# A change to a kernel

A Trainium2 kernel in raw Bass. Each change is traced through the code before it is run; then its result is given, and at the end why.

## The inputs

From the reference program:

~~~python
D_MODEL = 1024
BATCH = 1
SEQ = 256
DEPTH = 2
GRID_W = 64
CTX_LEN = 256
N_EVEN = (DEPTH + 1) // 2
N_ODD = DEPTH // 2
EPS = 1e-6
A_CH = D_MODEL // 2
CONV_K = 31
B_CH = D_MODEL // 2
B_HEADS = 8
B_HD = B_CH // B_HEADS
CHUNK = 128
IN_E = 2 * A_CH + 2 * B_CH
QK_NOPE = 128
QK_ROPE = 64
V_HD = 128
MLA_HEADS = D_MODEL // V_HD
Q_RANK = 384
KV_RANK = 256
IN_O = Q_RANK + KV_RANK + QK_ROPE
ROPE_AXIS = QK_ROPE // 2
ROPE_FREQS = ROPE_AXIS // 2
ROPE_BASE = 10000.0
Q_BLOCK = 128
ATTN_SCALE = (QK_NOPE + QK_ROPE) ** -0.5
D_FF = 2816
N_EXPERTS = 8
TOP_K = 2
D_EXPERT = 3584
DEPTH_2 = 1
HEAD_DIM = 64
ATTN_SCALE_2 = HEAD_DIM ** -0.5
SWA_HEADS = 8
SWA_KV_HEADS = 2
SWA_WINDOW = 128
SWA_Q = SWA_HEADS * HEAD_DIM
SWA_KV = SWA_KV_HEADS * HEAD_DIM
SSM_WIDTH = 512
SSM_GROUP = 16
SSM_GROUPS = SSM_WIDTH // SSM_GROUP
SSM_STATE = 64
DT_MIN = 0.001
DT_MAX = 0.1
MOBA_HEADS = 8
MOBA_KV_HEADS = 2
MOBA_BLOCK = 256
MOBA_TOPK = 3
MOBA_Q_CHUNK = 64
MOBA_Q = MOBA_HEADS * HEAD_DIM
def setup_inputs(seed=0):
    out = dict(first_inputs(seed))
    for name, value in second_inputs(seed + 1).items():
        if name != "x":
            out[name + "_2"] = value
    return out
def setup_inputs(seed=0):
    import zlib
    import numpy as np
    out = dict(_drawn_inputs(seed))
    spreads = {}
    factors = {'e_conv_b': 8.0,
     'e_ln_a_g': 7.093,
     'e_ln_a_b': 7.167,
     'e_ln_v_g': 8.0,
     'e_ln_v_b': 8.0,
     'e_b_s': 8.0,
     'o_g_q': 8.0,
     'o_g_kv': 8.0,
     'norm_mix_2': 5.911,
     'sinks_2': 77.425,
     'lam_re_2': 64.0,
     'lam_im_2': 37.52,
     'log_step_2': 39.384,
     'b_re_2': 52.28,
     'b_im_2': 53.024,
     'c_re_2': 52.872,
     'c_im_2': 51.68,
     'norm_ffn_2': 8.721,
     'norm_final_2': 22.541}
    for name, (base, spread) in spreads.items():
        noise = np.random.default_rng([zlib.crc32(name.encode()), seed]).standard_normal(out[name].shape)
        drawn = base * np.exp(spread * noise) if base else spread * noise
        out[name] = __import__('jax').numpy.asarray(drawn.astype(out[name].dtype))
    for name, factor in factors.items():
        out[name] = (out[name] * factor).astype(out[name].dtype)
    return out
~~~

## The kernel

This version passes the check below. Parts that the changes do not touch are left out, as marked.

~~~python
from contextlib import ExitStack
import numpy as np
import concourse.bass as bass
from concourse import mybir
F32 = mybir.dt.float32
F32R = mybir.dt.float32r
I32 = mybir.dt.int32
ALU = mybir.AluOpType
ACT = mybir.ActivationFunctionType
AX = mybir.AxisListType.X
P = 128
D = 1024
T = 256
KT = D // P
DEPTH = 2
EPS = 1e-6
CONV_K = 31
PAD = CONV_K // 2
# ... lines 19 to 22 left out
MLA_SCALE = (NOPE + ROPE) ** -0.5
# ... lines 24 to 34 left out
SSM_TILES = 16
SSM_L = 128
FF2 = 4096
# ... lines 38 to 54 stand in the diff
def parts(n):
    return 2 if n in TWO_PARTS else 1
def landed(n):
    return 16 * sum(parts(m) for m in range(n % RING, n + 1, RING))
QUARTER, SPLIT = SLOT // 4, 4
# ... lines 60 to 69 stand in the diff
FFN_FIRST = 2
def pair_used(p):
    return FU_PAIR * (p + 1) + SPLIT
def half_used(half):
    return FU_UP + FU_DOWN * (half + 1) + SPLIT
# ... lines 75 to 79 left out
def columns(sizes):
    at, out = 0, {}
# ... lines 82 to 95 left out
(N_MIX0, N_FFN0, N_MIX1, N_KV, N_Q, N_MOE, N_END1, N_MIX2, N_FFN2, N_END2) = range(10)
def tiles_before(n):
    return sum(kt for kt, _, _ in NORMS[:n])
def modulated_before(n):
    return sum(kt for kt, _, mod in NORMS[:n] if mod)
# ... lines 101 to 114 left out
def build(nc, A, out):
    with ExitStack() as ctx:
        def sb(name, *shape, dt=F32):
            return ctx.enter_context(nc.sbuf_tensor(name, list(shape), dt))
        def sem(name):
            return ctx.enter_context(nc.semaphore(name))
# ... lines 121 to 125 left out
        s_w2_in0 = sem("w2_in0")
        s_w2_in1 = sem("w2_in1")
        s_w2_in2 = sem("w2_in2")
# ... lines 129 to 140 stand in the diff
        s_mod_ready = sem("mod_ready")
        s_norm_sq = sem("norm_sq")
        s_norm_sum = sem("norm_sum")
        s_norm_std = sem("norm_std")
# ... lines 145 to 147 left out
        s_z_ready = sem("z_ready")
        s_sig_ready = sem("sig_ready")
        s_pad_zero = sem("pad_zero")
        s_a_ready = sem("a_ready")
        s_v_act = sem("v_act")
# ... lines 153 to 155 left out
        s_u_act = sem("u_act")
# ... lines 157 to 160 left out
        s_lna_mean = sem("lna_mean")
        s_lna_centered = sem("lna_centered")
        s_lna_sq = sem("lna_sq")
        s_lna_std = sem("lna_std")
# ... lines 165 to 256 left out
        w_in = [s_w_in0, s_w_in1, s_w_in2]
        w2_in = [s_w2_in0, s_w2_in1, s_w2_in2]
        psum = ctx.enter_context(nc.psum_tensor("psum", [P, 8, 512], F32))
        def bank(b):
            return psum[:, b, :]
        def bank2(b):
            return psum[:, b, :].rearrange("p (s t) -> p s t", s=2)
        ring = sb("ring", P, RING, SLOT)
        X = sb("X", P, 2, KT, T)
        H = sb("H", P, 2, KT, T)
        const = sb("const", P, N_CONST)
        param = sb("param", P, N_PARAM)
        ones = sb("ones", P, P)
# ... lines 270 to 278 stand in the diff
        def cn(name):
            a, b = CONST_COLS[name]
            return const[:, a:b]
        def pr(name):
            a, b = PARAM_COLS[name]
            return param[:, a:b]
        ident = cn("ident")
# ... lines 286 to 294 left out
        with nc.sbuf_tensor("region", [P, REGION], F32) as region:
            pass
        region_r = sb("region_r", P, REGION, dt=F32R)
        def reg(at, *shape):
            return placed(region, at, shape)
        def reg_r(at, *shape):
            return placed(region_r, at, shape)
        sq = reg(0, KT, 512)
        apad = reg(4096, 4, 2, T + 2 * PAD)
        cat = reg(6400, KT, 512)
        vln = reg(10496, 4, 512)
        sig = reg(12544, 4, 512)
        mixer_small = reg(14592, 2560)
        ln_v_g, ln_v_b = reg(14592, 512), reg(15104, 512)
# ... lines 309 to 315 stand in the diff
        g_hi, g_lo = reg_r(11264, SPLIT, 512), reg_r(13312, SPLIT, 512)
        fw_hi, fw_lo = reg_r(19456, SPLIT, 512), reg_r(21504, SPLIT, 512)
# ... lines 318 to 330 left out
        w_hi, w_lo = reg_r(13312, SPLIT, QUARTER), reg_r(17408, SPLIT, QUARTER)
# ... lines 332 to 382 left out
        def slot(n, k=KT, width=None):
            v = ring[:, n % RING, :]
            width = width or SLOT // k
            return v[:, 0:k * width].rearrange("p (k n) -> p k n", k=k)
        def cols(w, c, n, rows=None):
            w = w if rows is None else w[rows[0]:rows[1], :]
            return w[:, bass.ds(c, n)].rearrange("(k p) n -> p k n", p=P)
        @block.sync
        def _(sp):
# ... lines 392 to 430 stand in the diff
                    sp.wait_ge(s_ffn_lo, 8 * (q - RING + 1))
                up(CH_UP + q, 256 * q, A["e_ffn_w1"][0], A["e_ffn_w3"][0])
# ... lines 433 to 455 left out
            put_in(CH_WO + 1, slot(CH_WO + 1), cols(A["o_w_o"][0], 512, 512))
            def expert(e, it, first=False):
                for j in range(PER_EXPERT):
                    if first and j < RING:
# ... lines 460 to 470 stand in the diff
                expert(e, e)
            sp.wait_ge(s_items_ready, 2)
# ... lines 473 to 506 left out
            sp.dma_start(out, H[:, 0, :, :].rearrange("p k t -> p (k t)")).then_inc(s_out_stored, 16)
            sp.wait_ge(s_out_stored, 16)
        @block.tensor
        def _(pe):
            def group(dst, pairs, arriving=None):
                for i, (lhsT, rhs) in enumerate(pairs):
                    if arriving is not None:
                        pe.wait_ge(s_h_ready, tiles_before(arriving) + i + 1)
                    mm = pe.matmul(dst, lhsT, rhs, start=(i == 0), stop=(i == len(pairs) - 1))
                return mm
            def product(out, parts, start, stop):
                for n, (a_hi, a_lo, b_hi, b_lo) in enumerate(parts):
                    first, last = start and n == 0, stop and n == len(parts) - 1
# ... lines 520 to 523 left out
            def norm(n, squares):
                kt, sets, _ = NORMS[n]
                w = sets * T
                if n:
                    pe.wait_ge(s_norm_std, n)
                for k in range(kt):
                    pe.wait_ge(s_norm_sq, tiles_before(n) + k + 1)
                    mm = pe.matmul(bank(7)[:, 0:w], ones[:, :], squares[:, k, 0:w], start=(k == 0), stop=(k == kt - 1))
                mm.then_inc(s_norm_sum, 1)
            def h_tiles(n):
                pe.wait_ge(s_h_ready, tiles_before(n) + NORMS[n][0])
# ... lines 535 to 614 stand in the diff
                    pe.wait_ge(w_in[n % RING], landed(n))
                c = (i % 4) * P
                group(bank(i), [(slot(n)[:, k, c:c + P], cat[:, k, :]) for k in range(KT)]).then_inc(s_mix_ready, 1)
            pe.wait_ge(s_x_updated, X_MIX0)
            pe.sem_inc(s_ffn_used, SPLIT)
# ... lines 620 to 641 left out
            for half in range(2):
                pe.wait_ge(s_ffn_free, FT + 2 + half)
# ... lines 644 to 776 left out
            def expert(it):
                def turn(j):
                    pe.wait_ge(s_eh_ready, UPS * it + j + 3)
                    pe.wait_ge(s_he_ready, UPS * it + j + 1)
                    if j < 2:
                        pe.wait_ge(s_y_added, 4 * it + 3 + j)
                    for i in range(2):
                        mm = pe.transpose(psum[:, 4 + j % 2, i * P:(i + 1) * P], e_h[:, j % 2, i * P:(i + 1) * P], ident)
                    mm.then_inc(s_ht_ready, 1)
# ... lines 786 to 874 left out
            def scores(a):
                q, k, _, rows, g = head_parts(a)
# ... lines 877 to 887 left out
            def values(a):
                _, _, v, rows, g = head_parts(a)
# ... lines 890 to 980 left out
            pe.wait_ge(s_norm_std, N_FFN2 + 1)
# ... lines 982 to 995 left out
        def up_unit(c, u):
            k, at = 2 * (u % 4), P * (u // 4)
            return slot(CH_UP + c)[:, k:k + 2, :].rearrange("p k (w n) -> p k w n", w=2)[:, :, :, at:at + P]
        def down_unit(half, k):
            return slot(CH_DOWN + 3 * half + k // 8)[:, k % 8, :]
        def ff1_unit(c, u):
            k, at = 4 * (u % 2), T * (u // 2)
# ... lines 1003 to 1010 stand in the diff
        def _(act):
            def norm(n, src, squares, ready, dim, meanwhile=None):
# ... lines 1013 to 1020 left out
                act.wait_ge(s_norm_sum, n + 1)
                act.activation(rstd[:, n % 2, 0:w], bank(7)[:, 0:w], ACT.Sqrt, bias=EPS, scale=1.0 / dim).then_inc(s_norm_std, 1)
            def shift(n):
                kt, sets, _ = NORMS[n]
                layer, at = norm_place(n)
                for k in range(kt):
                    act.wait_ge(s_norm_scaled, modulated_before(n) + k + 1)
                    for s in range(sets):
                        a = act.activation(H[:, s, k, :], H[:, s, k, :], ACT.Identity, bias=mod[:, layer, at + k, s:s + 1])
                    a.then_inc(s_h_ready, 1)
            def updated(base):
                return lambda k: act.wait_ge(s_x_updated, base + k + 1)
            def turned_over(k):
# ... lines 1034 to 1042 stand in the diff
            act.wait_ge(s_ssm_theta2, 2)
# ... lines 1044 to 1086 stand in the diff
                               scale=pr("ln_a_g")[:, i:i + 1]).then_inc(s_cat_ready, 1)
            def ffn_hi(c, cs, u):
                act.wait_ge(s_ffn_used, 8 * c + u + 1)
                act.activation(fw_hi[:, u % SPLIT, :].rearrange("p (k w n) -> p k w n", k=2, w=2), up_unit(cs, u), ACT.Copy
                               ).then_inc(s_ffn_hi, 1)
            def ffn_first():
                act.wait_ge(w_in[CH_UP % RING], landed(CH_UP))
# ... lines 1094 to 1101 left out
            def ffn_silu(p, ps):
                act.wait_ge(s_ffn_used, pair_used(p))
                act.activation(ffn_s[:, ps % 3, :], bank(2 * (ps % 3)), ACT.Silu).then_inc(s_ffn_silu, 1)
# ... lines 1105 to 1109 left out
            for c in range(FFN_FIRST):
                act.wait_ge(w_in[(CH_UP + c) % RING], landed(CH_UP + c))
                ffn_up(c, c)
            with act.Fori(0, 3) as i:
                for q in range(3):
                    n = CH_UP + FFN_FIRST + q
                    act.wait_ge(w_in[n % RING], 32 * i + landed(n))
# ... lines 1117 to 1140 left out
            for h in range(MLA_HEADS):
                act.wait_ge(s_kn_ready, h + 1)
                act.activation(k_n[:, h, :, :], bank2(h % 4), ACT.Copy).then_inc(s_kn_sb, 1)
            for h in range(MLA_HEADS):
                act.wait_ge(s_q_ready, h + 1)
                act.activation(q_n[:, h, :], bank(h % 4)[:, 0:T], ACT.Copy)
                act.activation(q_r[0:64, h, :], bank(h % 4)[0:64, T:2 * T], ACT.Copy).then_inc(s_q_sb, 1)
            UNITS = 2 * MLA_HEADS
            for u in range(UNITS + 3):
                if u < UNITS:
# ... lines 1151 to 1153 left out
                    act.activation(probs[:, u % 3, :], bank(u % 3), ACT.Exp, bias=neg_max[:, u % 4:u % 4 + 1],
                                   scale=MLA_SCALE, accum_out=row_sum[:, u % 4:u % 4 + 1]).then_inc(s_exp_ready, 1)
# ... lines 1156 to 1162 left out
                if u >= 3 and (u - 3) % 2:
                    h = (u - 3) // 2
                    act.wait_ge(s_pv_ready, 2 * h + 2)
                    act.activation(o_T[:, h, :], bank(5 + h % 2)[:, 0:T], ACT.Copy).then_inc(s_o_sb, 1)
            norm(N_MOE, X, sq_moe, updated(X_FFN0), D)
            shift(N_MOE)
            for i in range(4):
                act.wait_ge(s_htok_t, i + 1)
                act.activation(h_hi[:, i // 2, 512 * (i % 2):512 * (i % 2) + 512], bank(1 + i), ACT.Copy).then_inc(s_htok_hi, 1)
            act.wait_ge(s_gap_ready, 1)
            act.activation(g2, gap, ACT.Exp).then_inc(s_gap_exp, 1)
            def tokens_hi(it):
                for b in range(2):
                    act.wait_ge(s_gather_ready, 2 * it + b + 1)
                    act.activation(x_hi[:, 4 * b:4 * b + 4, :].rearrange("p k s -> p (k s)"), bank(b), ACT.Copy).then_inc(s_xg_hi, 1)
            def expert(it):
# ... lines 1179 to 1187 stand in the diff
                        act.activation(putT, bank(6)[:, 0:T], ACT.Copy).then_inc(s_put_sb, 1)
                    if r == 3 and 1 <= j <= UPS:
                        act.activation(e_silu[:, (j - 1) % 2, :], bank((j - 1) % 2)[:, 0:256], ACT.Silu).then_inc(s_up_silu, 1)
                    if r == 3 and 2 <= j <= UPS + 1:
                        act.wait_ge(s_ht_ready, UPS * it + j - 1)
                        act.activation(he_hi[:, 2 * j - 4:2 * j - 2, :].rearrange("p k s -> p (k s)"),
                                       bank(4 + j % 2)[:, 0:256], ACT.Copy).then_inc(s_he_hi, 1)
                act.wait_ge(s_quarter_used, QUARTERS * (it + 1) + SPLIT)
                act.activation(ye[:, 0:512], bank(6), ACT.Copy).then_inc(s_ye_sb, 1)
# ... lines 1197 to 1203 left out
            norm(N_MIX2, X, sq_moe, lambda k: act.wait_ge(s_h_ready, tiles_before(N_END1) + k + 1), D)
# ... lines 1205 to 1214 left out
            def soft(a):
                act.wait_ge(s_am_ready, a + 1)
                for i, (lo, hi) in enumerate(((0, P), (P, 384))):
                    x = act.activation(p2[:, a % 2, lo:hi], p2[:, a % 2, lo:hi], ACT.Exp, bias=a_neg[:, a % 2, i:i + 1],
                                       scale=SCALE2, accum_out=a_sum[:, a % 2, i:i + 1])
# ... lines 1220 to 1284 left out
            def ff2(d, ds):
                for k in range(4):
# ... lines 1287 to 1291 left out
                    act.activation(f2_hi[:, k, :], ff2_unit(ds, k), ACT.Copy).then_inc(s_ff_hi, 1)
# ... lines 1293 to 1304 left out
        def _(dve):
            def norm(n, src, dst, g, signal):
                kt, sets, _ = NORMS[n]
                dve.wait_ge(s_norm_std, n + 1)
# ... lines 1309 to 1316 left out
            def modulated(n):
                layer, at = norm_place(n)
                norm(n, X, H, lambda k, s: gain[:, 2 * layer + at // 24, k, s:s + 1], s_norm_scaled)
            def column(name):
                return lambda k, s: pr(name)[:, k:k + 1]
            def add_gated(dst_tile, ready, count, b, layer, at, sets):
                dve.wait_ge(ready, count)
                for s in range(sets):
# ... lines 1325 to 1351 stand in the diff
            dve.tensor_tensor(sc[1], lr, sc[0], ALU.mult).then_inc(s_ssm_theta2, 1)
            dve.tensor_tensor(sc[4], li, sc[0], ALU.mult)
            dve.drain()
            magic = 1.5 * 2.0 ** 23
            dve.tensor_scalar(sc[5], sc[4], 1.0 / (2 * np.pi), magic, ALU.mult, ALU.add)
# ... lines 1357 to 1383 left out
            dve.tensor_tensor(sc[0], sc[0], sc[1], ALU.add)
            dve.tensor_tensor(sc[4], sc[4], sc[5], ALU.subtract)
# ... lines 1386 to 1405 stand in the diff
            dve.drain()
            for i in range(4):
# ... lines 1408 to 1412 left out
            for i in range(4):
                dve.tensor_scalar(vln[:, i, :], vln[:, i, :], v_mv[:, i, 0:1], v_rs[:, i:i + 1], ALU.subtract, ALU.mult)
            dve.drain()
            dve.wait_ge(s_mixer_in, 16)
# ... lines 1417 to 1444 stand in the diff
            dve.wait_ge(s_lna_std, 1)
            dve.reciprocal(rstd[:, 0, :], rstd[:, 0, :])
            dve.drain()
            for i in range(4):
                dve.tensor_tensor(cat[:, i, :], cat[:, i, :], rstd[:, 0, :], ALU.mult).then_inc(s_lna_scaled, 1)
            for i in range(KT):
                add_gated(i, s_mix_ready, i + 1, i, 0, 16, 2)
            def ffn_lo(c, cs, u):
                dve.wait_ge(s_ffn_hi, 8 * c + u + 1)
                hi, lo = (v[:, u % SPLIT, :].rearrange("p (k w n) -> p k w n", k=2, w=2) for v in (fw_hi, fw_lo))
                dve.tensor_tensor(lo, up_unit(cs, u), hi.bitcast(F32), ALU.subtract).then_inc(s_ffn_lo, 1)
# ... lines 1456 to 1607 left out
            def tokens_lo(it):
                for b in range(2):
                    k = slice(4 * b, 4 * b + 4)
                    dve.wait_ge(s_xg_hi, 2 * it + b + 1)
                    dve.tensor_tensor(x_lo[:, k, :].rearrange("p k s -> p (k s)"), bank(b),
                                      x_hi[:, k, :].rearrange("p k s -> p (k s)").bitcast(F32), ALU.subtract).then_inc(s_xg_ready, 1)
            def add_y(it, b):
# ... lines 1615 to 1617 left out
                dve.tensor_tensor(y, y, bank2(2 + b), ALU.add).then_inc(s_y_added, 1)
            def expert(it):
# ... lines 1620 to 1626 stand in the diff
                        dve.wait_ge(s_up_silu, UPS * it + i + 1)
                        dve.tensor_tensor(e_h[:, i % 2, :], e_silu[:, i % 2, :], bank(i % 2)[:, 256:512], ALU.mult
                                          ).then_inc(s_eh_ready, 1)
                    if r == 3 and 2 <= j <= UPS + 1:
                        k = slice(2 * j - 4, 2 * j - 2)
# ... lines 1632 to 1639 left out
                dve.wait_ge(s_quarter_used, QUARTERS * (it + 1) + SPLIT)
# ... lines 1641 to 1649 left out
            for i in range(KT):
                x = X[:, 0, i, :]
                dve.scalar_tensor_tensor(x, y_T[:, i, :], mod[:, 1, 40 + i, 0:1], x, ALU.mult, ALU.add).then_inc(s_x_updated, 1)
# ... lines 1653 to 1677 left out
            def state_scan(r, c):
                at = slice(c * SSM_L, (c + 1) * SSM_L)
# ... lines 1680 to 1804 left out
        def _(pool):
# ... lines 1806 to 1849 left out
            for half in range(2):
                rows = slice(64 * half, 64 * half + 64)
# ... lines 1852 to 1887 left out
def pack(v):
# ... lines 1889 to 1895 left out
    conv = np.asarray(v["e_conv_w"])[0].reshape(CONV_K, 4, P).transpose(2, 1, 0).reshape(P, 4 * CONV_K)
    step = np.repeat(np.asarray(v["log_step_2"])[0].reshape(16, 2).T, 64, axis=0)
    cols = {"c": c, "norm_g": tiles(v["norm_g"]), "b_ada": tiles(v["b_ada"]), "final_g": tiles(v["final_g"]),
            "norm_mix": tiles(v["norm_mix_2"]), "norm_ffn": tiles(v["norm_ffn_2"]), "norm_final": tiles(v["norm_final_2"]),
            "conv_b": tiles(v["e_conv_b"]), "ln_a_g": tiles(v["e_ln_a_g"]), "ln_a_b": tiles(v["e_ln_a_b"]),
# ... lines 1901 to 1910 left out
    mixer = np.concatenate(ln + [w_s, b_s], axis=1)
# ... lines 1912 to 1915 left out
def kernel(**inputs):
# ... lines 1917 to 1921 left out
    arrays, A = {}, {}
    for name, value in given.items():
        a = np.ascontiguousarray(value)
        arrays[f"in_{name}"] = a
        A[name] = nc.dram_tensor(f"in_{name}", a.shape, mybir.dt.from_np(a.dtype), kind="ExternalInput").ap()
# ... lines 1927 to 1930 left out
~~~

## The check

Each version is built for the chip and then run in the instruction-level simulator with its race detector on. The run must end, and the outputs must be finite and agree with the reference within bounds. A version can fail by a data race, a semaphore race, a deadlock, NaN or inf, wrong values, a read of memory that it has not written, or a refusal by the build. The simulator fills memory that was never written with NaN and refuses most reads of bytes that still belong to an earlier tile.

## Change 1, to the kernel above

~~~diff
--- before.py
+++ after.py
@@ -38,17 +38,20 @@
 SLOPES = 2.0 ** (-8.0 * np.arange(1, N_HEADS2 + 1) / N_HEADS2)
 RING = 3
 SLOT = 4096
-CH_ADA0, CH_Z, CH_ADA1, CH_OUT0 = 0, 12, 16, 28
-CH_UP, CH_DOWN, CH_KV, CH_Q, CH_UKV, CH_UQ, CH_WO = 30, 41, 47, 48, 49, 50, 52
-N_FIRST = 54
+N_ADA = 24
+CH_OUT0 = N_ADA
+CH_UP, CH_DOWN, CH_KV, CH_Q, CH_UKV, CH_UQ, CH_WO = 26, 37, 43, 44, 45, 46, 48
+N_FIRST = 50
 TWO_PARTS = range(CH_UP, CH_DOWN)
 UPS, DOWNS = D_EXPERT // 256, ET // 4
 PER_EXPERT = UPS + DOWNS
-ADA_BANKS = (0, 1, 3)
-ADA_SPLIT = 3
-ADA_USED0 = ADA_SPLIT + 4 * 12
-def ada_chunk_used(layer, j):
-    return ADA_USED0 + j + 1 if layer else ADA_SPLIT + 4 * (j + 1)
+ADA_BANKS = (4, 5, 6)
+ADA_FIRST = 4
+COL_GROUPS = 4
+Z_GROUPS = 16
+def ada_after(m):
+    return ADA_FIRST + m - 2 if m >= 2 else None
+Z_LAST_ADA = ada_after(Z_GROUPS - 1)
 C2_A, C2_B, C2_QA, C2_QM, C2_GATE, C2_SWA, C2_MOBA, C2_GLU, C2_SSM, C2_OUT, C2_FF1, C2_FF2 = (
     0, 1, 2, 3, 4, 10, 11, 12, 13, 14, 16, 24)
 N_SECOND = 32
@@ -60,10 +63,12 @@
 QUARTERS, UP_QUARTERS = 4 * PER_EXPERT, 4 * UPS
 def expert_landed(j):
     return 16 * sum(2 if m < UPS else 1 for m in range(j % RING, j + 1, RING))
-FIRST_TOTAL = [landed(N_FIRST - RING + s) for s in range(RING)]
+def expert_slot(j):
+    return (N_FIRST + j) % RING
+FIRST_TOTAL = [16 * sum(parts(m) for m in range(s, N_FIRST, RING)) for s in range(RING)]
 EXPERT_TOTAL = [expert_landed(PER_EXPERT - RING + s) for s in range(RING)]
 def expert_chunk_ready(it, j):
-    return FIRST_TOTAL[j % RING] + expert_landed(j) + it * EXPERT_TOTAL[j % RING]
+    return FIRST_TOTAL[expert_slot(j)] + expert_landed(j) + it * EXPERT_TOTAL[j % RING]
 FU_PAIR = 4
 FU_UP = FU_PAIR * FT
 FU_DOWN = FT
@@ -129,12 +134,13 @@
         s_mixer_in = sem("mixer_in")
         s_ssm_in = sem("ssm_in")
         s_ones_ready = sem("ones_ready")
+        s_gate_in = sem("gate_in")
+        s_val_in = sem("val_in")
+        s_v_in = sem("v_in")
+        s_u_in = sem("u_in")
+        s_silu_zero = sem("silu_zero")
         s_silu_c = sem("silu_c")
-        s_silu_hi = sem("silu_hi")
-        s_silu_lo = sem("silu_lo")
         s_ada_sel = sem("ada_sel")
-        s_ada_hi = sem("ada_hi")
-        s_ada_lo = sem("ada_lo")
         s_ada_used = sem("ada_used")
         s_ada_row = sem("ada_row")
         s_ada_cols = sem("ada_cols")
@@ -270,9 +276,8 @@
         mod = sb("mod", P, DEPTH, 48, 2)
         gain = sb("gain", P, 4, KT, 2)
         rstd = sb("rstd", P, 2, 512)
-        silu_c = sb("silu_c", P, KT, 2)
-        silu_r = sb("silu_r", P, KT, 4, dt=F32R)
-        ada_sel = sb("ada_sel", 4, 2)
+        silu_c = sb("silu_c", P, KT, 32)
+        ada_sel = sb("ada_sel", P, 2)
         small = sb("small", P, 400)
         def ctx_half(t):
             return t[:, 1].rearrange("p k t -> p (k t)").rearrange("p (i c) -> p i c", i=SSM_TILES)
@@ -309,7 +314,7 @@
         w_sT = reg(15616, B_HEADS, P)
         b_s = reg(16640, 4, P)
         ada_rows = reg(17152, RING, 512)
-        a_hi, a_lo = reg_r(18688, ADA_SPLIT, 1024), reg_r(21760, ADA_SPLIT, 1024)
+        z_gate, z_val, z_v, z_u = reg(0, KT, 512), reg(6400, KT, 512), reg(18688, KT, 512), reg(0, KT, 512)
         ffn_h = reg(0, FT, 512)
         sq_ffn = reg(0, KT, 512)
         f_hi, f_lo = reg_r(11264, 2, KT, T), reg_r(15360, 2, KT, T)
@@ -392,39 +397,32 @@
             sp.dma_start(const[:, :], A["const"]).then_inc(s_small_in, 16)
             sp.dma_start(param[:, :], A["param"]).then_inc(s_small_in, 16)
             sp.dma_start(X[:, :, :, :], A["x"].rearrange("p (s k t) -> p s k t", s=2, k=KT)).then_inc(s_x_in, 16)
-            sp.dma_start(mixer_small, A["mixer"]).then_inc(s_mixer_in, 16)
             def put_in(n, dst, src):
                 sp.dma_start(dst, src).then_inc(w_in[n % RING], 16)
             def ada(n, layer, c):
                 put_in(n, slot(n), cols(A["w_ada"][layer], c, 512))
-            for n in range(RING):
-                ada(n, 0, 512 * n)
-            with sp.Fori(1, 12 // RING) as i:
-                for q in range(RING):
-                    sp.wait_ge(s_ada_lo, 4 * (RING * i + q - RING + 1))
-                    ada(q, 0, 512 * (RING * i + q))
-            for q, c in enumerate((0, 512, 1536, 1024)):
-                if q < RING:
-                    sp.wait_ge(s_ada_lo, 4 * (CH_Z + q - RING + 1))
-                else:
-                    sp.wait_ge(s_z_ready, 4 * (q - RING + 1))
-                put_in(CH_Z + q, slot(CH_Z + q), cols(A["e_w_in"][0], c, 512))
-            for q in range(RING):
-                sp.wait_ge(s_z_ready, 4 * (q + 2))
-                ada(CH_ADA1 + q, 1, 512 * q)
-            with sp.Fori(1, 12 // RING) as i:
-                for q in range(RING):
-                    sp.wait_ge(s_ada_used, ada_chunk_used(1, RING * i + q - RING))
-                    ada(CH_ADA1 + q, 1, 512 * (RING * i + q))
+            for n in range(N_ADA):
+                if n == ADA_FIRST:
+                    sp.wait_ge(s_norm_sum, 1)
+                    sp.dma_start(z_gate, cols(A["e_w_in"][0], 512, 512)).then_inc(s_gate_in, 16)
+                    sp.dma_start(z_val, cols(A["e_w_in"][0], 0, 512)).then_inc(s_val_in, 16)
+                    sp.dma_start(z_v, cols(A["e_w_in"][0], 1536, 512)).then_inc(s_v_in, 16)
+                    sp.dma_start(mixer_small, A["mixer"]).then_inc(s_mixer_in, 16)
+                if n == ADA_FIRST + 7:
+                    sp.wait_ge(s_z_ready, 7)
+                    sp.dma_start(z_u, cols(A["e_w_in"][0], 1024, 512)).then_inc(s_u_in, 16)
+                if n >= RING:
+                    sp.wait_ge(s_ada_used, n - RING + 1)
+                ada(n, n // 12, 512 * (n % 12))
             for q in range(2):
-                sp.wait_ge(s_ada_used, ada_chunk_used(1, 12 - RING + q))
+                sp.wait_ge(s_ada_used, N_ADA - RING + q + 1)
                 put_in(CH_OUT0 + q, slot(CH_OUT0 + q), cols(A["e_w_out"][0], 512 * q, 512))
             def up(n, c, w1, w3):
                 put_in(n, slot(n)[:, :, 0:256], cols(w1, c, 256))
                 put_in(n, slot(n)[:, :, 256:512], cols(w3, c, 256))
             for q in range(D_FF // 256):
                 if q == 0:
-                    sp.wait_ge(s_ada_used, ada_chunk_used(1, 11))
+                    sp.wait_ge(s_ada_used, N_ADA)
                 elif q < RING:
                     sp.wait_ge(s_mix_ready, 4 * q)
                 else:
@@ -460,11 +458,12 @@
                         sp.wait_ge(*((s_q_ready, MLA_HEADS), (s_wo_ready, 4), (s_wo_ready, 8))[j])
                     else:
                         sp.wait_ge(s_split_lo, QUARTERS * it + 4 * (j - RING + 1))
+                    n = N_FIRST + j
                     if j < UPS:
-                        up(j, 256 * j, A["o_exp_w1"][0, e], A["o_exp_w3"][0, e])
+                        up(n, 256 * j, A["o_exp_w1"][0, e], A["o_exp_w3"][0, e])
                     else:
                         d = j - UPS
-                        put_in(j, slot(j, 4, D), A["o_exp_w2"][0, e, 512 * d:512 * d + 512, :].rearrange(
+                        put_in(n, slot(n, 4, D), A["o_exp_w2"][0, e, 512 * d:512 * d + 512, :].rearrange(
                             "(k p) n -> p k n", p=P))
             expert(0, 0, first=True)
             with sp.Fori(1, N_EXPERTS) as e:
@@ -535,80 +534,84 @@
             pe.wait_ge(s_small_in, 32)
             pe.wait_ge(s_ones_ready, 1)
             norm(N_MIX0, sq)
-            pe.sem_inc(s_ada_used, ADA_SPLIT)
-            def ada_three(layer, j, ready=None):
-                def turn(q):
-                    pe.wait_ge(s_ada_row, 12 * layer + j + q + 1)
-                    rows, sel = (2, ident[0:2, 0:2]) if layer else (4, ada_sel[:, :])
-                    for i in range(4):
-                        mm = pe.matmul(psum[:, 2, bass.ds(8 * (j + q) + 2 * i, 2)], ada_rows[0:rows, q, i * P:(i + 1) * P],
-                                       sel, start=True, stop=True)
-                    mm.then_inc(s_ada_cols, 1)
-                for q in range(RING):
-                    if layer:
-                        ready(q)
-                        group(psum[0:2, ADA_BANKS[q], :], [(silu_c[:, k, :], slot(CH_ADA1 + q)[:, k, :]) for k in range(KT)]
-                              ).then_inc(s_ada_used, 1)
-                    for u in range(0 if layer else 4):
-                        pe.wait_ge(s_ada_lo, 4 * (j + q) + u + 1)
-                        for k in range(2):
-                            for w in (a_hi, a_lo):
-                                mm = pe.matmul(psum[0:4, ADA_BANKS[q], :], silu_r[:, 2 * u + k, :],
-                                               w[:, (4 * q + u) % ADA_SPLIT, 512 * k:512 * k + 512],
-                                               start=(u == 0 and k == 0 and w is a_hi), stop=(u == 3 and k == 1 and w is a_lo))
-                        mm.then_inc(s_ada_used, 1)
-                    if q:
-                        turn(q - 1)
-                turn(RING - 1)
-            pe.wait_ge(s_silu_lo, 1)
+            def ada(c):
+                pe.wait_ge(w_in[c % RING], landed(c))
+                if c >= RING:
+                    pe.wait_ge(s_ada_row, c - RING + 1)
+                w, b = slot(c), ADA_BANKS[c % RING]
+                for k in range(KT):
+                    g = 32 * (k % COL_GROUPS)
+                    mm = pe.matmul(psum[g:g + 32, b, :], silu_c[:, k, :], w[:, k, :], start=(k < COL_GROUPS),
+                                   stop=(k >= KT - COL_GROUPS))
+                mm.then_inc(s_ada_used, 1)
+            def ada_turn(c):
+                pe.wait_ge(s_ada_row, c + 1)
+                at = 96 * (c // 12) + 8 * (c % 12)
+                for i in range(4):
+                    mm = pe.matmul(psum[:, 7, at + 2 * i:at + 2 * i + 2], ada_rows[:, c % RING, i * P:(i + 1) * P],
+                                   ada_sel[:, :], start=True, stop=True)
+                mm.then_inc(s_ada_cols, 1)
+            pe.wait_ge(s_silu_c, 1)
             pe.wait_ge(s_ada_sel, 1)
-            with pe.Fori(0, 12 // RING) as i:
-                ada_three(0, RING * i)
-            for c in range(2):
-                n = CH_Z + c
-                pe.wait_ge(w_in[n % RING], landed(n))
-                if c == 0:
-                    pe.wait_ge(s_mod_ready, 1)
+            pe.wait_ge(s_norm_std, 1)
+            for c in range(ADA_FIRST):
+                ada(c)
+                if c:
+                    ada_turn(c - 1)
+            ada_turn(ADA_FIRST - 1)
+            for m in range(Z_GROUPS):
+                i, part = m // 2 if m < 8 else m % 4, m % 2 if m < 8 else m // 4
+                if m < 8:
+                    if m < 2:
+                        pe.wait_ge(*((s_gate_in, 16), (s_val_in, 16))[m])
+                    if i >= 2:
+                        pe.wait_ge(s_a_ready, i - 1)
+                    w = z_val if part else z_gate
+                    group(bank2(2 * (i % 2) + part), [(w[:, k, i * P:(i + 1) * P], H[:, :, k, :]) for k in range(KT)],
+                          N_MIX0 if m == 0 else None).then_inc(s_z_ready, 1)
+                elif part == 2:
+                    if i == 0:
+                        pe.wait_ge(s_v_in, 16)
+                    pe.wait_ge(s_a_ready, 3 + i // 2)
+                    group(bank(i), [(H[:, i // 2, k, (i % 2) * P:(i % 2 + 1) * P], z_v[:, k, :]) for k in range(KT)]
+                          ).then_inc(s_z_ready, 1)
                 else:
-                    pe.wait_ge(s_norm_std, 1)
-                for i in range(4):
-                    group(bank2(4 * c + i), [(slot(n)[:, k, i * P:(i + 1) * P], H[:, :, k, :]) for k in range(KT)],
-                          None if c or i else N_MIX0).then_inc(s_z_ready, 1)
-            n = CH_Z + 2
-            pe.wait_ge(w_in[n % RING], landed(n))
-            for t in range(4):
-                pe.wait_ge(s_sig_ready, t + 1)
-                group(bank(4 + t), [(H[:, t // 2, k, (t % 2) * P:(t % 2 + 1) * P], slot(n)[:, k, :]) for k in range(KT)]
-                      ).then_inc(s_z_ready, 1)
-            n = CH_Z + 3
-            pe.wait_ge(w_in[n % RING], landed(n))
-            for i in range(4):
-                pe.wait_ge(s_a_ready, i + 1)
-                group(bank2(i), [(slot(n)[:, k, i * P:(i + 1) * P], H[:, :, k, :]) for k in range(KT)]
-                      ).then_inc(s_z_ready, 1)
+                    if i == 0:
+                        pe.wait_ge(s_u_in, 16)
+                    pe.wait_ge(s_v_act, i + 1)
+                    group(bank2(i), [(z_u[:, k, i * P:(i + 1) * P], H[:, :, k, :]) for k in range(KT)]
+                          ).then_inc(s_z_ready, 1)
+                if ada_after(m) is not None:
+                    ada(ada_after(m))
+                    if m > 2:
+                        ada_turn(ada_after(m) - 1)
+            ada_turn(Z_LAST_ADA)
             pe.wait_ge(s_mixer_in, 16)
             pe.wait_ge(s_v_ln, 4)
             for j in range(4):
+                pe.wait_ge(s_u_act, j + 1)
                 for half in range(2):
                     h = 2 * j + half
                     for t in range(4):
-                        mm = pe.matmul(psum[64 * half:64 * half + 64, 4 + j, t * P:(t + 1) * P],
+                        mm = pe.matmul(psum[64 * half:64 * half + 64, j, t * P:(t + 1) * P],
                                        vln[:, t, h * 64:h * 64 + 64], w_sT[:, h, :], start=True, stop=True)
                 mm.then_inc(s_sgu_ready, 1)
-            pe.wait_ge(s_u_act, 4)
-            with pe.Fori(0, 12 // RING) as i:
-                ada_three(1, RING * i, lambda q: pe.wait_ge(w_in[(CH_ADA1 + q) % RING], 16 * i + landed(CH_ADA1 + q)))
+            for c in range(Z_LAST_ADA + 1, N_ADA):
+                ada(c)
+                if c > Z_LAST_ADA + 1:
+                    ada_turn(c - 1)
+            ada_turn(N_ADA - 1)
             for i in range(4):
                 pe.wait_ge(s_conv_ready, i + 1)
-                mm = pe.matmul(bank(0), ones[:, :], cat[:, i, :], start=(i == 0), stop=(i == 3))
+                mm = pe.matmul(bank(4), ones[:, :], cat[:, i, :], start=(i == 0), stop=(i == 3))
             mm.then_inc(s_lna_sum, 1)
             for i in range(4):
                 pe.wait_ge(s_lna_sq, i + 1)
-                mm = pe.matmul(bank(3), ones[:, :], sq[:, i, :], start=(i == 0), stop=(i == 3))
+                mm = pe.matmul(bank(5), ones[:, :], sq[:, i, :], start=(i == 0), stop=(i == 3))
             mm.then_inc(s_lna_sum, 1)
             pe.wait_ge(s_bo_ready, 4)
             pe.wait_ge(s_cat_ready, 4)
-            pe.wait_ge(s_mod_ready, 2)
+            pe.wait_ge(s_mod_ready, 3)
             for i in range(8):
                 n = CH_OUT0 + i // 4
                 if i % 4 == 0:
@@ -1003,8 +1006,6 @@
             return slot(C2_FF1 + c)[:, k:k + 4, at:at + T]
         def ff2_unit(d, k):
             return slot(C2_FF2 + d, 4, D)[:, k, :]
-        def ada_unit(q, u):
-            return ring[:, q, 1024 * u:1024 * u + 1024]
         def norm_place(n):
             return {N_MIX0: (0, 0), N_FFN0: (0, 24), N_MIX1: (1, 0), N_MOE: (1, 24)}[n]
         @block.scalar
@@ -1034,9 +1035,8 @@
                 if k == 0:
                     act.drain()
             act.wait_ge(s_small_in, 32)
-            act.activation(silu_c[:, :, :].rearrange("p k s -> p (k s)"), pr("c"), ACT.Silu).then_inc(s_silu_c, 1)
-            act.drain()
-            act.activation(silu_r[:, :, 0:2], silu_c[:, :, :], ACT.Copy).then_inc(s_silu_hi, 1)
+            act.wait_ge(s_silu_zero, 1)
+            act.activation(silu_c[:, :, 0:2], pr("c").rearrange("p (k s) -> p k s", k=KT), ACT.Silu).then_inc(s_silu_c, 1)
             act.activation(scr[:, 0, :], pr("log_step"), ACT.Exp).then_inc(s_ssm_theta, 1)
             act.wait_ge(s_ssm_theta2, 1)
             act.activation(mag, scr[:, 1, :], ACT.Exp).then_inc(s_ssm_sin, 1)
@@ -1044,43 +1044,38 @@
             act.activation(sin1, scr[:, 2, :], ACT.Sin)
             act.activation(scr[:, 3, :], scr[:, 2, :], ACT.Sin, scale=0.5).then_inc(s_ssm_sin, 1)
             norm(N_MIX0, X, sq, lambda k: act.wait_ge(s_x_in, 16), D)
-            def ada_row(layer, j, q):
-                rows = slice(0, 2 if layer else 4)
-                act.wait_ge(s_ada_used, ada_chunk_used(layer, j + q))
-                act.activation(ada_rows[rows, q, :], psum[rows, ADA_BANKS[q], :], ACT.Copy).then_inc(s_ada_row, 1)
-            def ada_three(j, ready):
-                for q in range(RING):
-                    ready(q)
-                    for u in range(4):
-                        act.wait_ge(s_ada_used, 4 * (j + q) + u + 1)
-                        act.activation(a_hi[:, (4 * q + u) % ADA_SPLIT, :], ada_unit(q, u), ACT.Copy).then_inc(s_ada_hi, 1)
-                        if q and u == 1:
-                            ada_row(0, j, q - 1)
-                ada_row(0, j, RING - 1)
-            with act.Fori(0, 12 // RING) as i:
-                ada_three(RING * i, lambda q: act.wait_ge(w_in[q], 16 * i + 16))
+            def ada_row(c):
+                act.wait_ge(s_ada_used, c + 1)
+                if c >= RING:
+                    act.wait_ge(s_ada_cols, c - RING + 1)
+                act.activation(ada_rows[:, c % RING, :], bank(ADA_BANKS[c % RING]), ACT.Copy).then_inc(s_ada_row, 1)
+            for c in range(ADA_FIRST):
+                ada_row(c)
             shift(N_MIX0)
-            for i in range(4):
-                act.wait_ge(s_z_ready, 5 + i)
-                act.activation(sig[:, i, :], bank(4 + i), ACT.Sigmoid).then_inc(s_sig_ready, 1)
-            for i in range(4):
-                act.wait_ge(s_z_ready, 9 + i)
-                act.activation(vln[:, i, :], bank(4 + i), ACT.Gelu_apprx_tanh).then_inc(s_v_act, 1)
+            for m in range(Z_GROUPS):
+                i = m // 2 if m < 8 else m % 4
+                if m < 8 and m % 2 == 0:
+                    act.wait_ge(s_z_ready, m + 1)
+                    act.activation(sig[:, i, :], bank(2 * (i % 2)), ACT.Sigmoid).then_inc(s_sig_ready, 1)
+                elif 8 <= m < 12:
+                    act.wait_ge(s_z_ready, m + 1)
+                    act.activation(vln[:, i, :], bank(i), ACT.Gelu_apprx_tanh).then_inc(s_v_act, 1)
+                elif m >= 12:
+                    act.wait_ge(s_z_ready, m + 1)
+                    act.activation(cat[:, 4 + i, :], bank(i), ACT.Gelu_apprx_tanh).then_inc(s_u_act, 1)
+                if ada_after(m) is not None:
+                    ada_row(ada_after(m))
             act.wait_ge(s_v_var, 1)
             act.activation(v_rs, v_mv[:, :, 1], ACT.Sqrt, bias=EPS).then_inc(s_v_std, 1)
-            for i in range(4):
-                act.wait_ge(s_z_ready, 13 + i)
-                act.activation(cat[:, 4 + i, :], bank(i), ACT.Gelu_apprx_tanh).then_inc(s_u_act, 1)
-            with act.Fori(0, 12 // RING) as i:
-                for q in range(RING):
-                    ada_row(1, RING * i, q)
+            for c in range(Z_LAST_ADA + 1, N_ADA):
+                ada_row(c)
             act.wait_ge(s_lna_sum, 1)
-            act.activation(rstd[:, 1, :], bank(0), ACT.Copy, scale=1.0 / 512).then_inc(s_lna_mean, 1)
+            act.activation(rstd[:, 1, :], bank(4), ACT.Copy, scale=1.0 / 512).then_inc(s_lna_mean, 1)
             for i in range(4):
                 act.wait_ge(s_lna_centered, i + 1)
                 act.activation(sq[:, i, :], cat[:, i, :], ACT.Square).then_inc(s_lna_sq, 1)
             act.wait_ge(s_lna_sum, 2)
-            act.activation(rstd[:, 0, :], bank(3), ACT.Sqrt, bias=EPS, scale=1.0 / 512).then_inc(s_lna_std, 1)
+            act.activation(rstd[:, 0, :], bank(5), ACT.Sqrt, bias=EPS, scale=1.0 / 512).then_inc(s_lna_std, 1)
             for i in range(4):
                 act.wait_ge(s_lna_scaled, i + 1)
                 act.activation(cat[:, i, :], cat[:, i, :], ACT.Silu, bias=pr("ln_a_b")[:, i:i + 1],
@@ -1179,9 +1174,9 @@
                 for q in range(QUARTERS):
                     j, r = divmod(q, 4)
                     if r == 0:
-                        act.wait_ge(w_in[j % RING], expert_chunk_ready(it, j))
+                        act.wait_ge(w_in[expert_slot(j)], expert_chunk_ready(it, j))
                     act.wait_ge(s_quarter_used, QUARTERS * it + q + 1)
-                    act.activation(w_hi[:, q % SPLIT, :], ring[:, j % RING, r * QUARTER:(r + 1) * QUARTER], ACT.Copy
+                    act.activation(w_hi[:, q % SPLIT, :], ring[:, expert_slot(j), r * QUARTER:(r + 1) * QUARTER], ACT.Copy
                                    ).then_inc(s_split_hi, 1)
                     if q == 5:
                         act.wait_ge(s_put_turned, it + 1)
@@ -1325,27 +1320,29 @@
                     x = X[:, s, dst_tile, :]
                     i = dve.scalar_tensor_tensor(x, bank2(b)[:, s, :], mod[:, layer, at + dst_tile, s:s + 1], x, ALU.mult, ALU.add)
                 i.then_inc(s_x_updated, 1)
-            def modulation(layer):
-                dve.wait_ge(s_ada_cols, 12 * (layer + 1))
-                b = pr("b_ada")[:, 48 * layer:48 * layer + 48]
-                dve.tensor_tensor(mod[:, layer, :, :], psum[:, 2, 0:96].rearrange("p (v s) -> p v s", s=2),
-                                  b.unsqueeze(2).broadcast_to([P, 48, 2]), ALU.add).then_inc(s_mod_ready, 1)
-                dve.drain()
-                for w in range(2):
+            def modulation(layer, first, last, gains):
+                dve.wait_ge(s_ada_cols, 12 * layer + last // 4)
+                b = pr("b_ada")[:, 48 * layer + first:48 * layer + last]
+                at = 96 * layer
+                dve.tensor_tensor(mod[:, layer, first:last, :],
+                                  psum[:, 7, at + 2 * first:at + 2 * last].rearrange("p (v s) -> p v s", s=2),
+                                  b.unsqueeze(2).broadcast_to([P, last - first, 2]), ALU.add).then_inc(s_mod_ready, 1)
+                dve.drain()
+                for w in gains:
                     i = 2 * layer + w
                     g = pr("norm_g")[:, 8 * i:8 * i + 8]
                     dve.scalar_tensor_tensor(gain[:, i, :, :], mod[:, layer, 24 * w + 8:24 * w + 16, :], 1.0,
                                              g.unsqueeze(2).broadcast_to([P, KT, 2]), ALU.add, ALU.mult)
                 dve.drain()
+            dve.memset(silu_c[:, :, :], 0.0).then_inc(s_silu_zero, 1)
             dve.memset(ones[:, :], 1.0).then_inc(s_ones_ready, 1)
             dve.sem_inc(s_ffn_free, 3)
             dve.sem_inc(s_eh_ready, 2)
             dve.sem_inc(s_he_ready, 2)
             dve.sem_inc(s_ff1_free, 3)
             dve.wait_ge(s_small_in, 32)
-            dve.tensor_tensor(ada_sel[:, :], ident[0:4, 0:2], ident[0:4, 2:4], ALU.add).then_inc(s_ada_sel, 1)
-            dve.wait_ge(s_silu_hi, 1)
-            dve.tensor_tensor(silu_r[:, :, 2:4], silu_c[:, :, :], silu_r[:, :, 0:2].bitcast(F32), ALU.subtract).then_inc(s_silu_lo, 1)
+            dve.tensor_reduce(ada_sel[:, :], ident.rearrange("p (g c) -> p c g", g=COL_GROUPS)[:, 0:2, :], AX, ALU.add
+                              ).then_inc(s_ada_sel, 1)
             lr, li = pr("lam_re"), pr("lam_im")
             sc = [scr[:, i, :] for i in range(10)]
             dve.wait_ge(s_ssm_theta, 1)
@@ -1386,20 +1383,26 @@
             dve.drain()
             dve.tensor_tensor(f_re, sc[0], sc[8], ALU.mult)
             dve.tensor_tensor(f_im, sc[4], sc[8], ALU.mult).then_inc(s_ssm_f, 1)
-            with dve.Fori(0, 12 // RING) as i:
-                for q in range(RING):
-                    for u in range(4):
-                        dve.wait_ge(s_ada_hi, 4 * (RING * i + q) + u + 1)
-                        b = (4 * q + u) % ADA_SPLIT
-                        dve.tensor_tensor(a_lo[:, b, :], ada_unit(q, u), a_hi[:, b, :].bitcast(F32), ALU.subtract
-                                          ).then_inc(s_ada_lo, 1)
-            modulation(0)
+            modulation(0, 0, 16, (0,))
             modulated(N_MIX0)
             dve.wait_ge(s_pad_zero, 1)
             for i in range(4):
                 dve.wait_ge(s_sig_ready, i + 1)
-                dve.tensor_tensor(apad[:, i, :, PAD:PAD + T], bank2(i), sig[:, i, :].rearrange("p (s t) -> p s t", s=2),
+                dve.wait_ge(s_z_ready, 2 * i + 2)
+                dve.tensor_tensor(apad[:, i, :, PAD:PAD + T], bank2(2 * (i % 2) + 1), sig[:, i, :].rearrange("p (s t) -> p s t", s=2),
                                   ALU.mult).then_inc(s_a_ready, 1)
+            taps = pr("conv_w").rearrange("p (i k) -> p i k", i=4)
+            conv = [cat[:, i, :].rearrange("p (s t) -> p s t", s=2) for i in range(4)]
+            for i in range(4):
+                dve.tensor_scalar(conv[i], apad[:, i, :, 0:T], taps[:, i, 0:1], pr("conv_b")[:, i:i + 1], ALU.mult, ALU.add)
+            dve.drain()
+            def conv_taps(first, last):
+                with dve.Fori(first, last) as k:
+                    for i in range(4):
+                        dve.scalar_tensor_tensor(conv[i], apad[:, i, :, bass.ds(k, T)], taps[:, i, bass.ds(k, 1)], conv[i],
+                                                 ALU.mult, ALU.add)
+                    dve.drain()
+            conv_taps(1, CONV_K // 2 + 1)
             for i in range(4):
                 dve.wait_ge(s_v_act, i + 1)
                 dve.bn_stats(v_stats[:, i, :], vln[:, i, :])
@@ -1417,28 +1420,20 @@
             dve.tensor_tensor(vln, vln, ln_v_g.unsqueeze(1).broadcast_to([P, 4, 512]), ALU.mult)
             dve.drain()
             dve.tensor_tensor(vln, vln, ln_v_b.unsqueeze(1).broadcast_to([P, 4, 512]), ALU.add).then_inc(s_v_ln, 4)
-            taps = pr("conv_w").rearrange("p (i k) -> p i k", i=4)
-            conv = [cat[:, i, :].rearrange("p (s t) -> p s t", s=2) for i in range(4)]
-            for i in range(4):
-                dve.tensor_scalar(conv[i], apad[:, i, :, 0:T], taps[:, i, 0:1], pr("conv_b")[:, i:i + 1], ALU.mult, ALU.add)
-            dve.drain()
-            with dve.Fori(1, CONV_K - 1) as k:
-                for i in range(4):
-                    dve.scalar_tensor_tensor(conv[i], apad[:, i, :, bass.ds(k, T)], taps[:, i, bass.ds(k, 1)], conv[i],
-                                             ALU.mult, ALU.add)
-                dve.drain()
+            conv_taps(CONV_K // 2 + 1, CONV_K - 1)
             for i in range(4):
                 dve.scalar_tensor_tensor(conv[i], apad[:, i, :, CONV_K - 1:CONV_K - 1 + T], taps[:, i, CONV_K - 1:CONV_K],
                                          conv[i], ALU.mult, ALU.add).then_inc(s_conv_ready, 1)
             dve.wait_ge(s_u_act, 4)
             for j in range(4):
                 dve.wait_ge(s_sgu_ready, j + 1)
-                dve.tensor_tensor(sig[:, j, :].rearrange("p (n t) -> p n t", n=4), bank(4 + j).rearrange("p (n t) -> p n t", n=4),
+                dve.tensor_tensor(sig[:, j, :].rearrange("p (n t) -> p n t", n=4), bank(j).rearrange("p (n t) -> p n t", n=4),
                                   b_s[:, j, :].unsqueeze(1).broadcast_to([P, 4, P]), ALU.add)
             dve.drain()
             for j in range(4):
                 dve.tensor_tensor(cat[:, 4 + j, :], cat[:, 4 + j, :], sig[:, j, :], ALU.mult).then_inc(s_bo_ready, 1)
-            modulation(1)
+            modulation(0, 16, 48, (1,))
+            modulation(1, 0, 48, (0, 1))
             dve.wait_ge(s_lna_mean, 1)
             for i in range(4):
                 dve.tensor_tensor(cat[:, i, :], cat[:, i, :], rstd[:, 1, :], ALU.subtract).then_inc(s_lna_centered, 1)
@@ -1620,7 +1615,7 @@
                 for q in range(QUARTERS):
                     j, r = divmod(q, 4)
                     dve.wait_ge(s_split_hi, QUARTERS * it + q + 1)
-                    dve.tensor_tensor(w_lo[:, q % SPLIT, :], ring[:, j % RING, r * QUARTER:(r + 1) * QUARTER],
+                    dve.tensor_tensor(w_lo[:, q % SPLIT, :], ring[:, expert_slot(j), r * QUARTER:(r + 1) * QUARTER],
                                       w_hi[:, q % SPLIT, :].bitcast(F32), ALU.subtract).then_inc(s_split_lo, 1)
                     if r == 3 and 1 <= j <= UPS:
                         i = j - 1
~~~

### Trace

1. Hunks in order.
 - Constants: 24 ada chunks come first, CH_OUT0=24, CH_UP=26, N_FIRST=50, ADA_BANKS (4,5,6), Z_GROUPS=16.
 - Expert slots: `expert_slot(j)` and new FIRST_TOTAL.
 - Semaphores: gate/val/v/u_in and silu_zero added, hi/lo ones removed.
 - Buffers: silu_c [P,8,32], ada_sel [P,2]; z_gate, z_val, z_v and z_u in the region.
 - SP: new load order. Experts use N_FIRST+j.
 - PE: column-grouped ada, turns into bank 7, 16 z groups interleaved, sgu in banks 0-3, layer norm sums in banks 4 and 5.
 - ACT: ada_row, interleaved activations, ring slot in the expert.
 - DVE: sliced modulation, memset, tensor_reduce, the first part of the conv moved before the bn_stats, and modulation called three times.

2. Slot arithmetic. `CH_OUT0 + q` waits for 22 and 23 ada_used, so chunks 21 and 22 (slots 0 and 1) are consumed. CH_UP (26, slot 2) waits for 24. CH_UP+1 (slot 0) waits s_mix_ready 4, the last use of chunk 24. Experts: n=50 is slot 2, held by CH_UQ+1=47, under the s_q_ready wait; 51 and 52 follow WO 48 and 49. FIRST_TOTAL sums by slot, reached through expert_slot, and expert_landed by residue of j. These agree. The second phase's first refills of the ring are in left-out lines, and no claim is made on them.

3. Region bytes, in floats. z_gate 0-4096 covers sq. SP waits `s_norm_sum, 1`, so the PE has read sq. z_val 6400-10496 covers cat; the DVE writes cat only after waiting s_z_ready 8 at i=3, which counts all eight gate/value groups. z_u replaces z_gate after s_z_ready 7, and the gate groups are m=0,2,4,6, so m=6 is counted. z_v is 18688-22784, short of fw_lo's end at 23552. z_u is overwritten by sq in the layer norm only after ACT itself waited z_ready 16. No overlap remains open.

4. Ada on the PE. k=0..3 start quadrants 0,32,64,96 and k=4..7 add to them. The Trainium skill's PSUM page makes the zero region bank × quadrant, so four starts in one bank do not clear each other. silu_c columns 2..31 are zero by the memset, which ACT waits for through s_silu_zero. ada_sel[p,c] sums ident[p,32g+c], which is 1 where p%32==c, so the turn adds the four partial rows. The column selection is [P,2]. The values are right.

5. Ada handshakes. c=3: PE waits ada_row 1, ACT waits cols 1, and SP waited used 1. c=5 at m=3: ada(5) waits row 3, then turn(4). c=17 at m=15: turn(16) follows, then turn(17). c=23: turn(22), then turn(23). SP at n=11 waits z_ready 7; PE reaches m=6 needing only chunks 0..7. No cycle is found.

6. Z banks. m=4 writes bank 0 after a_ready 1, m=6 writes bank 2 after a_ready 2. m=8,9 wait a_ready 3 for banks 0,1; m=10,11 wait 4 for banks 2,3. The u groups wait v_act i+1. sgu waits u_act j+1. Banks 4,5 in the layer norm follow ada_turn(23), which waited row 24. Each reuse is ordered.

7. Bank 7. Norm 0's sum is read by ACT before s_norm_std 1, which PE waits for. `modulation(0, 0, 16, (0,))` waits s_ada_cols 4; the PE's next turn is at m=3, behind m=0, which needs H and hence this modulation. That read is safe. Does `modulation(0, 16, 48, (1,))` have the same protection? It waits `s_ada_cols, 12*0 + 12`, reading columns 32..95 of bank 7. After sgu the PE runs `for c in range(Z_LAST_ADA + 1, N_ADA)`, c=18..23, and its turns write columns 144 and up of the same bank, on the same partitions. DVE's earlier waits are s_u_act 4 and s_sgu_ready 4, both met before turn(18). PE waits for no DVE signal there. Nothing orders these turns with the read. The PSUM page says TensorE writes and VectorE reads of one bank × quadrant collide even at disjoint columns. Whether they overlap in time depends on the conv against six chunk loads, but no order exists.

8. The moved conv on DVE. Previously the drains of the bn_stats and vln section stood between apad's writes and `dve.tensor_scalar(conv[i], apad[:, i, :, 0:T], ...)`. Now the neighbours are:
 - `dve.tensor_tensor(apad[:, i, :, PAD:PAD + T], ...).then_inc(s_a_ready, 1)` for i=0..3, then
 - `dve.tensor_scalar(conv[i], apad[:, i, :, 0:T], ...)` for i=0..3.
 Is there a drain or a wait on s_a_ready by DVE between them? The lines in between are only the Python views taps and conv. The read 0:256 overlaps the written 15:271. The first `dve.drain()` comes after all four reads. The Trainium skill's VectorE page says the built-in pipeline flush does not make a same-engine read-after-write safe; it wants a semaphore. It also says one intervening op cleared the measured cases, and the distance here is three, so silicon might return right values. In ordering terms, however, the write and read have neither a wait nor a drain. This kernel drains even between taps whose distance is four, consistent with a detector that wants it.

9. The rest of conv. conv[i] is written, drained, and updated from taps 1..15, then 16..29, with drains in conv_taps; the tail tap is 30. Thirty-one taps in all. cat[:, 4+i] written by ACT is a different half. The second modulation's gain drains before use, and PE waits mod_ready 3 before bank 7 is reused by the mix groups.

10. Weighing. Values, handshakes and slots hold. Two unordered pairs remain: the apad write and conv read on DVE with no drain between them, met first; and the bank 7 read against PE turns 18..23, met later. Both are races on memory, so the forecast is that the race detector stops the run at the apad read.

Verdict before the run: it fails with a data race (chance of passing: 10 in 100).

### Result

The version failed with a data race.

~~~text
RaceCondition: Single-core race (core 0)
READ(region) without proper synchronization with prior op WRITE(region) which is DVE instruction #50, but this READ is only synchronized with DVE instructions through #49.
Prior Instruction I-8550 : DVE TensorTensor wait:S[z_ready]>=6 out=[dt.float32@region_set+5255:[[25600, 128], [286, 2], [1, 256]]] in=[dt.float32@psum_set+512:[[4096, 128], [1, 512]], dt.float32@region_set+13568:[[25600, 128], [1, 512]]] op=AluOpType.mult  update:S[a_ready]++1
Current Instruction I-8556 : DVE TensorScalarPtr out=[dt.float32@region_set+7424:[[25600, 128], [1, 512]]] in=[dt.float32@region_set+5240:[[25600, 128], [286, 2], [1, 256]], dt.float32@param_set+259:[[441, 128], [1, 1]], dt.float32@param_set+178:[[441, 128], [1, 1]]] op0=AluOpType.mult reverse0=False op1=AluOpType.add reverse1=False apply_transpose=False is_tensor_scalar_addr=False is_scalar_tensor_tensor=False is_tensor_tensor_scan=False negate_second_output=False 
~~~

## Trying a fix

Step 8 found it: I-8550 is the apad product (z_ready>=6, so i=2), I-8556 the conv read of apad at region+5240. DVE #50 needs the missing drain. Step 7's unordered bank 7 read is mended too: modulation(1) goes first, waiting for all 24 turns.

~~~diff
--- before.py
+++ after.py
@@ -1392,4 +1392,5 @@
                 dve.tensor_tensor(apad[:, i, :, PAD:PAD + T], bank2(2 * (i % 2) + 1), sig[:, i, :].rearrange("p (s t) -> p s t", s=2),
                                   ALU.mult).then_inc(s_a_ready, 1)
+            dve.drain()
             taps = pr("conv_w").rearrange("p (i k) -> p i k", i=4)
             conv = [cat[:, i, :].rearrange("p (s t) -> p s t", s=2) for i in range(4)]
@@ -1433,6 +1434,6 @@
             for j in range(4):
                 dve.tensor_tensor(cat[:, 4 + j, :], cat[:, 4 + j, :], sig[:, j, :], ALU.mult).then_inc(s_bo_ready, 1)
+            modulation(1, 0, 48, (0, 1))
             modulation(0, 16, 48, (1,))
-            modulation(1, 0, 48, (0, 1))
             dve.wait_ge(s_lna_mean, 1)
             for i in range(4):
~~~

The drain finishes all four apad products before the first tap reads them. With modulation(1) first, s_ada_cols has reached 24, so no turn writes bank 7 during either read, and PE's next use stays behind s_mod_ready 3; no count changes. The remaining risk is a fault that the early stop hid, most likely in the left-out ring refills of the second phase, now that expert slots have shifted. Passing is more likely than not. Chance of passing: 77 in 100.

The patched version passed the check.

The run confirms that the drain closes the fault the detector named; the patch cures that fault for the check, and the patched version was not run on a chip. No run tested the swap of the modulation calls alone, so the bank 7 race is not proven as a fault of the check. The swap gives up overlap of `modulation(0, 16, 48, (1,))` with turns 18 to 23. The forecast's ring refill risk was a guess at left-out lines.

## Why change 1 failed

Program order on DVE alone does not count as synchronization between a write and a later read: the message gives that half of the rule. The passing run shows that a drain supplies the order. Before the change, the drains of the bn_stats and vln section stood in between. On the chip, the Trainium skill's VectorE page measured that one intervening DVE op removed stale reads; three stand here.

On a chip. Only the checker objects to this; by the code and the pages no harm to the result on a chip follows (not run).

The trace in hindsight. Step 8 decided it, but it is false where it says "the write and read have neither a wait nor a drain" for all i. Reads 0 and 1 are ordered: the i=3 product waits for s_z_ready 8, whose PE group first waited for s_a_ready 2. Only products 2 and 3 are open. Its "distance is four" and "the distance here is three" are counted in two ways, so they show no difference: both pairs have three ops between. That the detector wants a drain was a guess; the patched version shows only that a drain satisfies it.

Step 7's bank 7 pair recounts correctly (wait 12, columns 32 to 95, turns from 144). The failing run stopped before it, and the patched version does not have it, so no run shows whether the detector would object. Step 2 left the second phase to left-out lines.

To carry over. When a block is moved up on one engine's queue, list the drains it used to follow. For each write and read pair, check whether something such as a drain, a wait on a semaphore that the write itself raises, or a semaphore path through another engine covers that particular index, since a path may cover only the early ones.
